# A change to a kernel

A Trainium2 kernel in Tile for eight cores. Each change is traced through the code before it is run; then its result is given, and at the end why.

## The inputs

From the reference program:

~~~python
D_MODEL = 2048
BATCH = 1
SEQ = 512
DEPTH = 2
CHUNK = 64
N_META = 16
D_A = D_MODEL // 2
CONV_WIDTH = 31
H_B = 8
DH_B = D_MODEL // (2 * H_B)
D_C = D_MODEL // 8
H_IDX = 16
D_IDX = 64
TOPK_MAX = 256
Q_BLOCK = 128
N_BUCKETS = 32
MAX_DISTANCE = 128
D_MIX_EVEN = D_A + H_B * DH_B
EVEN_SPLITS = (D_A, D_A, D_A, H_B * DH_B, D_C, H_B * DH_B, H_IDX * D_IDX, D_IDX, H_IDX)
P_EVEN = sum(EVEN_SPLITS)
H_C = 16
DK_C = D_MODEL // H_C
DV_C = D_MODEL // H_C
D_REC = H_C * DK_C
N_EVEN = (DEPTH + 1) // 2
N_ODD = DEPTH // 2
RMS_EPS = 1e-6
LN_EPS = 1e-5
NEG_INF = -1e30
kernel_name = 'chunk_causal_hybrid_conv_dsa_hgrn2'
_drawn_inputs = setup_float32
def setup_float32(seed: int = 0) -> dict:
    key = jax.random.key(0)
    ks = jax.random.split(key, 20)
    nrm = lambda k, shape, s: jax.random.normal(k, shape, jnp.float32) * s
    return {
        'x': nrm(ks[0], (BATCH, SEQ, D_MODEL), 1.0),
        'meta_tokens': nrm(ks[1], (N_META, D_MODEL), 1.0),
        'norm_gain': 1.0 + nrm(ks[2], (DEPTH, D_MODEL), 0.02),
        'final_norm_gain': 1.0 + nrm(ks[3], (D_MODEL,), 0.02),
        'rel_bias_table': nrm(ks[4], (N_BUCKETS, H_B), 0.5),
        'w_in_even': nrm(ks[5], (N_EVEN, D_MODEL, P_EVEN), D_MODEL ** -0.5),
        'conv_w': nrm(ks[6], (N_EVEN, CONV_WIDTH, D_A), CONV_WIDTH ** -0.5),
        'conv_b': nrm(ks[7], (N_EVEN, D_A), 0.01),
        'conv_ln_gain': 1.0 + nrm(ks[8], (N_EVEN, D_A), 0.02),
        'conv_ln_bias': nrm(ks[9], (N_EVEN, D_A), 0.01),
        'kv_norm_gain': 1.0 + nrm(ks[10], (N_EVEN, D_C), 0.02),
        'w_uk': nrm(ks[11], (N_EVEN, H_B, D_C, DH_B), D_C ** -0.5),
        'w_uv': nrm(ks[12], (N_EVEN, H_B, D_C, DH_B), D_C ** -0.5),
        'w_out_even': nrm(ks[13], (N_EVEN, D_MIX_EVEN, D_MODEL), D_MIX_EVEN ** -0.5),
        'w_in_odd': nrm(ks[14], (N_ODD, D_MODEL, 4 * D_REC), D_MODEL ** -0.5),
        'lb_logits': nrm(ks[15], (DEPTH, D_REC), 0.1),
        'rec_norm_gain': 1.0 + nrm(ks[16], (N_ODD, D_REC), 0.02),
        'w_out_odd': nrm(ks[17], (N_ODD, D_REC, D_MODEL), D_REC ** -0.5),
    }
def setup_float32(seed=0):
    import zlib
    import numpy as np
    out = dict(_drawn_inputs(seed))
    spreads = {}
    factors = {'norm_gain': 2.893,
     'final_norm_gain': 8.64,
     'conv_b': 8.0,
     'conv_ln_gain': 31.73,
     'conv_ln_bias': 58.231,
     'kv_norm_gain': 8.0,
     'lb_logits': 8.0,
     'rec_norm_gain': 25.773}
    for name, (base, spread) in spreads.items():
        noise = np.random.default_rng([zlib.crc32(name.encode()), seed]).standard_normal(out[name].shape)
        drawn = base * np.exp(spread * noise) if base else spread * noise
        out[name] = __import__('jax').numpy.asarray(drawn.astype(out[name].dtype))
    for name, factor in factors.items():
        out[name] = (out[name] * factor).astype(out[name].dtype)
    return out
def setup_inputs():
    return {k: jnp.asarray(v).astype(jnp.bfloat16) for k, v in setup_float32(0).items()}
~~~

## The kernel

This version passes the check below. Parts that the changes do not touch are left out, as marked.

~~~python
import math
import ml_dtypes
import numpy as np
import concourse.bass as bass
from concourse.libnrt import PhysicalAddress, get_dma_mask_from_physical, logical_to_physical_core_id
from concourse import mybir
BF = mybir.dt.bfloat16
F32 = mybir.dt.float32
ALU = mybir.AluOpType
ACT = mybir.ActivationFunctionType
AX = mybir.AxisListType
T = 528
D = 2048
NJ = 66
ALLAX = ("core_a", "core_b", "hbm")
NEG = -1.0e30
MARK = -3.0e38
VLEN = 656
HALF = ((0, 272), (272, 256))
def input_shard_spec():
    return {
        "conv_w": (None, None, ALLAX),
# ... lines 23 to 32 left out
def _bucket(rel):
    nb, max_exact = 16, 8
    ret = np.where(rel > 0, nb, 0)
    n = np.abs(rel)
    nf = np.maximum(n, 1).astype(np.float32)
    large = max_exact + (
        np.log(nf / np.float32(max_exact)) / np.float32(math.log(128 / max_exact)) * np.float32(nb - max_exact)
    ).astype(np.int32)
    large = np.minimum(large, nb - 1)
    return ret + np.where(n < max_exact, n, large)
def _chunk(t):
    return np.where(t < 16, 0, 1 + (t - 16) // 64)
class _Consts:
    def __init__(self):
        self.cols = []
        self.at = {}
        self.n = 0
    def add(self, name, a):
        full = np.zeros((128, a.shape[1]), np.float32)
        full[: a.shape[0]] = a
        self.at[name] = (self.n, a.shape[0], a.shape[1])
        self.cols.append(full)
        self.n += a.shape[1]
    def array(self):
        return np.concatenate(self.cols, 1)
# ... lines 58 to 97 left out
def kernel(tc, ins, outs):
    nc = tc.nc
    G = [list(range(8))]
    pid = nc.partition_id()
    V, S, P, PE = nc.vector, nc.scalar, nc.gpsimd, nc.tensor
# ... lines 103 to 107 left out
    vtab = nc.dram_tensor("vtab_own", [8, VLEN], BF)
    def dbg(name, ap, shape, dt):
        if not DBG:
            return
        d = nc.dram_tensor("dbg_" + name, shape, dt)
        dma(out=d[:], in_=ap)
# ... lines 114 to 117 left out
    wiv = ins["w_in_odd"][0].rearrange("(k p) n -> p k n", p=128)
    def gather(cc_pool_dst, src, pat):
        with tc.collective(replica_groups=G, shared_outs=[cc_pool_dst], sems=1) as cc:
            inc = cc.remote_dma_broadcast_einops(cc_pool_dst, src, remote_sem=cc.sems[0], repeat=pat)
            cc.wait_inc(cc.sems[0], inc, acquire=[cc_pool_dst])
    def a2a(dst, src):
        with tc.collective(replica_groups=G, shared_outs=[dst], sems=1) as cc:
            inc = cc.remote_dma_broadcast_einops(dst, src, remote_sem=cc.sems[0], rearrange="R p S f -> S p R f")
            cc.wait_inc(cc.sems[0], inc, acquire=[dst])
    per = tc.sbuf_pool(name="per", bufs=1)
    per_p = per.__enter__()
    ar_cm = tc.sbuf_pool(name="arena", bufs=1)
    ar = ar_cm.__enter__()
    def A(name, shape, dt, off):
        return ar.tile(shape, dt, name=name, offset=off)
# ... lines 133 to 136 left out
    def wide():
        return psw.tile([128, 2, 512], F32, name="wide", tag="wide")
    def one():
        return pso.tile([128, 512], F32, name="one", tag="one")
    def oneb():
        return pso.tile([128, 1024], BF, name="oneb", tag="one")
    cbt = per_p.tile([128, cb.n], BF, name="cbt")
    cft = per_p.tile([128, cf.n], F32, name="cft")
    def B(name, rows=None, lo=0, hi=None):
        o, r, n = cb.at[name]
        return cbt[: (rows or r), o + lo : o + (n if hi is None else hi)]
    def F(name, rows=None, lo=0, hi=None):
        o, r, n = cf.at[name]
        return cft[: (rows or r), o + lo : o + (n if hi is None else hi)]
    mh = per_p.tile([128, 8], F32, name="mh")
    pv = per_p.tile([128, 64], F32, name="pv")
    wout1 = per_p.tile([128, 16, 256], BF, name="wout1")
    win2 = [None] * 4
    h = per_p.tile([128, 2, T], F32, name="h")
    rh1 = per_p.tile([128, T], F32, name="rh1")
    rs1 = per_p.tile([128, 8], F32, name="rs1")
    hg = [per_p.tile([128, 2, n], BF, name=f"hg{i}") for i, (_, n) in enumerate(HALF)]
    def rstd_cols(ss, n, scale, eps, pool, nm, eng=None):
        v = pool.tile([128, 8], F32, name=nm + "_v")
        r = pool.tile([128, 8], F32, name=nm + "_r")
        (eng or V).tensor_scalar(v[:, :n], ss, scale, eps, ALU.mult, ALU.add)
        P.tensor_tensor(r[:, :n], v[:, :n], mh[:, :n], ALU.pow)
        return r
    def bcast_hl(cols, m, pool, nm):
        hl = pool.tile([128, m, 2], BF, name=f"{nm}_hl")
        V.tensor_copy(hl[:, :, 0], cols)
        V.tensor_tensor(hl[:, :, 1], cols, hl[:, :, 0], ALU.subtract)
        return hl
    def bcast_row(hl, m, pool, nm):
        pt = oneb()
        PE.transpose(pt[: 2 * m, :128], hl[:].rearrange("p a b -> p (a b)"), B("id"))
        rw = pool.tile([2 * m, 128], BF, name=f"{nm}_rw")
        S.copy(rw[:], pt[: 2 * m, :128])
        return rw
    def bcast_mm(dsts, rw, m):
        for j, o in enumerate(dsts):
            PE.matmul(o, B("pair", 2 * m, lo=j, hi=j + 1).to_broadcast([2 * m, 128]), rw[:, : o.shape[-1]], start=True, stop=True)
    def bcast(dsts, cols, m, pool, nm):
        bcast_mm(dsts, bcast_row(bcast_hl(cols, m, pool, nm), m, pool, nm), m)
    man = tc.manual_schedule()
    man.__enter__()
    with tc.sbuf_pool(name="l0", bufs=1) as l0:
        warm = l0.tile([1, 8], F32, name="warm")
        sso = l0.tile([128, 8], F32, name="sso")
        ub = l0.tile([128, 30 + T], BF, name="ub")
# ... lines 187 to 192 left out
        prow0 = l0.tile([16, 128], BF, name="prow0")
        prow = l0.tile([36, 128], BF, name="prow")
        prow2 = l0.tile([10, 128], BF, name="prow2")
        NP = {"g0": 0}
# ... lines 197 to 200 left out
        def prm(name, ap, rows, eng=nc.gpsimd):
            NP[name] = 16 + cur[0]
            if cur[0] < 36:
                eng.dma_start(out=prow[cur[0] : cur[0] + rows], in_=ap)
            else:
                eng.dma_start(out=prow2[cur[0] - 36 : cur[0] - 36 + rows], in_=ap)
            cur[0] += rows
# ... lines 208 to 212 left out
        def pc(name, i=0):
            return pv[:, NP[name] + i : NP[name] + i + 1]
# ... lines 215 to 234 left out
        def load_wm(si):
            base = (0, 1024, 3072, 4352, 2048)[si]
            dma(out=wm[:, si], in_=w1v[:, :, bass.ds(pid * 128 + base, 128)])
# ... lines 238 to 245 left out
        def spin(n):
            po_ = one()
            for _ in range(n):
                PE.matmul(po_[:, :256], B("id"), cbt[:, 0:256], start=True, stop=True)
# ... lines 250 to 255 left out
        cwh = l0.tile([128, 31], F32, name="cwh")
        lnq = l0.tile([128, 2], F32, name="lnq")
# ... lines 258 to 260 left out
        xoT = l0.tile([128, 16, 66], BF, name="xoT")
# ... lines 262 to 268 left out
        def xtrans_half(n, half):
            pt = oneb()
            for k in range(8):
                kk = 8 * half + k
                PE.transpose(pt[:, 128 * k : 128 * k + 128], xt[n][:, 128 * kk : 128 * kk + 128], B("id"))
            dst = xT[:, 8 * half : 8 * half + 8, 16 + 128 * n : 144 + 128 * n]
            (S.copy if half == 0 else V.tensor_copy)(dst, pt[:].rearrange("p (a b) -> p a b", b=128))
        def xtrans(n):
            if n < 4:
                xtrans_half(n, 0)
                xtrans_half(n, 1)
            else:
                pt = oneb()
                for k in range(16):
                    PE.transpose(pt[:, 16 * k : 16 * k + 16], mt[:, 128 * k : 128 * k + 128], B("id", 16, hi=16))
                V.tensor_copy(xT[:, :, 0:16], pt[:, :256].rearrange("p (a b) -> p a b", b=16))
        gb_ = pv[:, 0:16].unsqueeze(2)
        rrall = l0.tile([128, 8], F32, name="rrall")
        dg = A("cdiag", [128, 31, 128], BF, 96128)
        def taps(lo, hi):
            for i in range(lo, hi):
                P.tensor_scalar(dg[:, i], B("id"), cwh[:, i : i + 1], 1.0, ALU.mult, ALU.mult)
        qbd = A("qbd", [128, 8, 2, 128], BF, 4096)
        gbc = gb_.to_broadcast([128, 16, 128])
        xog = l0.tile([128, 16, 66], BF, name="xog")
# ... lines 294 to 315 left out
        def qi_mm(half, hls=(0, 1)):
            if 0 in hls:
                pqs[half] = one()
            pq = pqs[half]
            t0 = 16 + 256 * half
            for hl in hls:
                for k in range(16):
                    PE.matmul(
                        pq[:, :256], wqi_hl[:, hl, k], xT[:, k, t0 : t0 + 256], start=(hl == 0 and k == 0), stop=(hl == 1 and k == 15)
                    )
        qsend = A("qsend", [128, 8, 2, 64], BF, 0)
        def qi_out(half):
            js = slice(32 * half, 32 * half + 32)
            pqv = pqs[half][:, :256].rearrange("p (j r) -> p r j", r=8)
            S.copy(qsend[:, :, 0, js], pqv)
            V.tensor_tensor(qsend[:, :, 1, js], pqv, qsend[:, :, 0, js], ALU.subtract)
        xn = A("xn", [128, 16, T], BF, 79232)
        def norm(k0, k1):
            for k in range(k0, k1):
                if k % 4 == 3:
                    S.activation(xn[:, k], xT[:, k], ACT.Copy, scale=pc("g0", k))
                else:
                    V.tensor_scalar(xn[:, k], xT[:, k], pc("g0", k), None, ALU.mult)
# ... lines 339 to 350 left out
        def project(si, halves=(0, 1), o=None, ks=range(16)):
            o = o or wide()
            for half in halves:
                for k in ks:
                    PE.matmul(
                        o[:, half, :264], wm[:, si, k], xn[:, k, 264 * half : 264 * half + 264], start=(k == 0), stop=(k == 15)
                    )
            return o
        def v2(ap):
            return ap.rearrange("p (a b) -> p a b", a=2)
        def scaled(dst, o):
            V.tensor_tensor(v2(dst), o[:, :, :264], v2(rh0[:]), ALU.mult)
        kw = l0.tile([66, 80], F32, name="kw")
        kn = l0.tile([66, 64], F32, name="kn")
        khl = l0.tile([66, 2, 2, 64], BF, name="khl")
        kmine = l0.tile([128, 132], BF, name="kmine")
# ... lines 367 to 371 left out
        wev = l0.tile([66, 2, 8], F32, name="wev")
# ... lines 373 to 384 left out
        rh0 = l0.tile([128, T], F32, name="rh0")
        tv = l0.tile([128, T], F32, name="tv", tag="tf32", bufs=2)
        kall = l0.tile([128, 8, 132], BF, name="kall")
        wsg = l0.tile([128, 8], F32, name="wsg")
        wab = l0.tile([128, 8], F32, name="wab")
        with tc.collective(replica_groups=G, shared_outs=[kall[:], qrecv[:], rrall[:]], sems=3) as cc:
            i2 = cc.remote_dma_broadcast_einops(rrall[:], rso[:, 0:1], remote_sem=cc.sems[2], repeat="R p f -> S p (R f)")
            cc.wait_inc(cc.sems[2], i2, acquire=[rrall[:]])
            i0 = cc.remote_dma_broadcast_einops(
                qrecv[:], qsend[:].rearrange("p a b c -> p a (b c)"), remote_sem=cc.sems[0], rearrange="R p S f -> S p R f"
# ... lines 395 to 398 left out
            P.tensor_copy(wm[:, 2, 0, 0:1], kmine[:, 0:1])
            cc.wait_inc(cc.sems[0], i0, acquire=[qrecv[:]])
            cc.wait_inc(cc.sems[1], i1, acquire=[kall[:]])
        rr0_hl = bcast_hl(rrall[:], 8, l0, "rr0")
        pgv = project(0, (0,))
# ... lines 404 to 413 left out
        tab = l0.tile([32, 8], BF, name="tab")
# ... lines 415 to 417 left out
        wuk = l0.tile([128, 2, 128], BF, name="wuk")
# ... lines 419 to 422 left out
        wuv = l0.tile([128, 8, 2, 128], BF, name="wuv")
# ... lines 424 to 428 left out
        def load_win(si):
            dma(out=win2[si][:], in_=wiv[:, :, bass.ds(pid * 256 + 2048 * si, 256)])
# ... lines 431 to 434 left out
        th = l0.tile([128, T], F32, name="th", tag="tf32", bufs=2)
# ... lines 436 to 468 left out
        m8 = l0.tile([128, 128], F32, name="m8")
        def topk_rounds(lo, hi):
            for it in range(lo, hi):
                a = work[it % 2] if it else score
                b_ = work[(it + 1) % 2]
                V.max(out=m8[:, 8 * it : 8 * it + 8], in_=a[:])
                if it < 15:
                    V.match_replace(out=b_[:], in_to_replace=m8[:, 8 * it : 8 * it + 8], in_values=a[:], imm_value=MARK)
# ... lines 477 to 485 left out
        craw = l0.tile([66, 256], F32, name="craw")
        ssc = l0.tile([128, 8], F32, name="ssc")
        junk2 = l0.tile([66, 256], BF, name="junk2")
# ... lines 489 to 492 left out
        cn = l0.tile([66, 256], BF, name="cn")
# ... lines 494 to 498 left out
        vt = l0.tile([8, VLEN], BF, name="vt")
# ... lines 500 to 502 left out
        WB = [144 + 128 * b for b in range(4)]
        bst = [A(f"bst{b}", [128, WB[b] + 8], BF, 27200 + (0, 320, 896, 1728)[b]) for b in range(4)]
        bias = [l0.tile([128, WB[b]], BF, name=f"bias{b}") for b in range(4)]
        bstm = l0.tile([16, 24], BF, name="bstm")
        biasm = l0.tile([16, 16], BF, name="biasm")
        def vap(j0, nj, w):
            return bass.AP(vtab, 520 - 8 * j0, [[VLEN, 8], [-8, nj], [1, w]])
# ... lines 510 to 512 left out
        def conv_half(half):
            for i in range(31):
                PE.matmul(pcv[:, half, :264], dg[:, i], ub[:, i + 264 * half : i + 264 * half + 264], start=(i == 0), stop=(i == 30))
        qT = l0.tile([128, T], BF, name="qT")
# ... lines 517 to 519 left out
        wukT = l0.tile([128, 256], BF, name="wukT")
# ... lines 521 to 523 left out
        cmine = l0.tile([128, 132], BF, name="cmine")
# ... lines 525 to 531 left out
        call = l0.tile([128, 8, 132], BF, name="call")
        with tc.collective(replica_groups=G, shared_outs=[call[:]], sems=1) as cc:
            inc = cc.remote_dma_broadcast_einops(call[:], cmine[:], remote_sem=cc.sems[0], repeat="R p f -> S p R f")
            cc.wait_inc(cc.sems[0], inc, acquire=[call[:]])
        cT = A("cT", [128, 2, T], BF, 8192)
        cv = call[:].rearrange("p r (a j) -> p a j r", a=2)
# ... lines 538 to 548 left out
        with tc.collective(replica_groups=G, shared_outs=[qlat[:]], sems=1) as cc:
# ... lines 550 to 552 left out
            P.tensor_copy(win2[1][:, 0, 0:1], gsend[:, 0, 0, 0:1])
            cc.wait_inc(cc.sems[0], inc, acquire=[qlat[:]])
        load_win(1)
        for a in range(2):
            S.copy(cT[:, a].rearrange("p (j r) -> p j r", r=8), cv[:, a])
        conv_half(1)
        uc = l0.tile([128, T], BF, name="uc")
        uq = l0.tile([128, T], BF, name="uq")
        S.activation(v2(uc[:]), pcv[:, :, :264], ACT.Identity, bias=pc("cb"))
        S.activation(uq[:], uc[:], ACT.Square)
        stt = l0.tile([128, 10], F32, name="stt")
        P.memset(stt[:], 0.0)
        ga = l0.tile([128, T], BF, name="ga")
        tga = l0.tile([128, T], BF, name="tga")
        grv = qlat[:].rearrange("p h (a j) -> p h a j", a=2)
        qpk = A("qpk", [128, 2, 5, 128], BF, 38400)
        for a in range(2):
# ... lines 570 to 572 left out
            V.tensor_copy(qpk[:, a, 4, 0:16].rearrange("p (h j) -> p h j", h=8), grv[:, :, a, 0:2])
        pp2 = oneb()
        PE.transpose(pp2[:, :10], prow2[:], B("id", 10, hi=10))
        V.tensor_copy(pv[:, 52:62], pp2[:, :10])
        lbd = per_p.tile([128, 2], F32, name="lbd")
        V.tensor_tensor(lbd[:], pv[:, NP["lb"] : NP["lb"] + 2], pv[:, NP["lb"] + 2 : NP["lb"] + 4], ALU.subtract)
        lbt = per_p.tile([128, 2], F32, name="lbt")
        S.activation(lbt[:], lbd[:], ACT.Tanh, scale=0.5)
        fsc = per_p.tile([128, 2], F32, name="fsc")
        fbi = per_p.tile([128, 2], F32, name="fbi")
        fmn = per_p.tile([128, 2], F32, name="fmn")
# ... lines 584 to 589 left out
        thr = l0.tile([128, 1], F32, name="thr")
        cand = l0.tile([128, 128], F32, name="cand")
# ... lines 592 to 594 left out
        nm = l0.tile([128, 264], BF, name="nm")
        V.scalar_tensor_tensor(nm[:], score[:], thr[:], B("causal"), ALU.is_lt, ALU.max)
        cs = A("cs", [128, 5, 256], BF, 10304)
        def latent_rows(n0, n1):
            for n in range(n0, n1):
                rows = min(128, T - 128 * n)
                pt = oneb()
                for a in range(2):
                    PE.transpose(pt[:rows, 128 * a : 128 * a + 128], cT[:, a, 128 * n : 128 * n + rows], B("id"))
                S.copy(cs[:rows, n], pt[:rows, :256])
        pgb = project(3, (0,), None, range(8))
        latent_rows(0, 2)
# ... lines 607 to 609 left out
        for n in range(5):
            rows, t0 = (16, 0) if n == 0 else (128, 16 + 128 * (n - 1))
            PE.matmul(pst[:rows, n : n + 1], uc[:, t0 : t0 + rows], B("ones", hi=1), start=True, stop=True)
            PE.matmul(pst[:rows, 5 + n : 6 + n], uq[:, t0 : t0 + rows], B("ones", hi=1), start=True, stop=True)
        S.copy(stt[:, 1:5], pst[:, 1:5])
        S.copy(stt[:, 6:10], pst[:, 6:10])
        S.copy(stt[:16, 0:1], pst[:16, 0:1])
        S.copy(stt[:16, 5:6], pst[:16, 5:6])
        sta = l0.tile([128, 8, 10], F32, name="sta")
        for b in range(4):
            P.tensor_copy(bias[b][:], bst[b][:, bass.ds(7 - pid, WB[b])])
        P.tensor_copy(biasm[:], bstm[:, bass.ds(7 - pid, 16)])
        with tc.collective(replica_groups=G, shared_outs=[sta[:]], sems=1) as cc:
            inc = cc.remote_dma_broadcast_einops(sta[:], stt[:], remote_sem=cc.sems[0], repeat="R p f -> S p R f")
            P.tensor_copy(win2[0][:, 0, 0:1], stt[:, 0:1])
            P.tensor_copy(win2[2][:, 0, 0:1], stt[:, 0:1])
            cc.wait_inc(cc.sems[0], inc, acquire=[sta[:]])
        load_win(0)
        load_win(2)
        def norm_stats():
            sts = l0.tile([128, 10], F32, name="sts")
            V.tensor_reduce(sts[:], sta[:].rearrange("p r n -> p n r"), AX.X, ALU.add)
            V.tensor_scalar(sts[:], sts[:], 1.0 / 1024, None, ALU.mult)
            mu2 = l0.tile([128, 5], F32, name="mu2")
            V.tensor_tensor(mu2[:], sts[:, 0:5], sts[:, 0:5], ALU.mult)
            V.tensor_tensor(mu2[:], sts[:, 5:10], mu2[:], ALU.subtract)
            V.tensor_scalar(mu2[:], mu2[:], 0.0, None, ALU.max)
            return sts, rstd_cols(mu2[:], 5, 1.0, 1e-5, l0, "rln")
        lnx = l0.tile([128, T], F32, name="lnx", tag="tf32", bufs=2)
        lns = l0.tile([128, T], BF, name="lns")
        amine = l0.tile([128, T], BF, name="amine")
        aall = A("aall", [128, 8, T], BF, 96128)
        def norm_cols(sts, rln):
            rm = l0.tile([128, 10], F32, name="rm")
            V.tensor_copy(rm[:, 0:5], rln[:, :5])
            V.tensor_tensor(rm[:, 5:10], sts[:, 0:5], rln[:, :5], ALU.mult)
            return bcast_hl(rm[:], 10, l0, "ln")
        def norm_apply(rw):
            prm_, p16 = wide(), one()
            pr2, pm2 = prm_[:, 0], prm_[:, 1]
            dst = [p16[:, :16]] + [pr2[:, 128 * n : 128 * n + 128] for n in range(4)]
            dst += [p16[:, 16:32]] + [pm2[:, 128 * n : 128 * n + 128] for n in range(4)]
            bcast_mm(dst, rw, 10)
            for t0, n_, pa_, pb_ in ((16, 512, pr2, pm2), (0, 16, p16[:, :16], p16[:, 16:32])):
                tsl = slice(t0, t0 + n_)
                V.tensor_tensor(lnx[:, tsl], uc[:, tsl], pa_, ALU.mult)
                V.tensor_tensor(lnx[:, tsl], lnx[:, tsl], pb_, ALU.subtract)
            P.tensor_scalar(lnx[:], lnx[:], lnq[:, 0:1], lnq[:, 1:2], ALU.mult, ALU.add)
        def norm_post():
            S.activation(lns[:], lnx[:], ACT.Tanh, scale=2.0)
            V.scalar_tensor_tensor(lns[:], lns[:], 1.0, lnx[:], ALU.add, ALU.mult)
        def amine_():
            V.tensor_tensor(amine[:], lns[:], ga[:], ALU.mult)
        oT = A("oT", [128, 2, 8, 66], BF, 58240)
        pend = {}
        def geom(b):
            return (16, 16, biasm) if b < 0 else (128, WB[b], bias[b])
        def att_qk(b, bank):
            rows, W, bs = geom(b)
            pieces = [(0, W)] if W <= 512 else [(0, 264), (264, 264)]
            for i, (s0, w) in enumerate(pieces):
                o = bank[:rows, i, :w]
                for a in range(2):
                    PE.matmul(o, qpk[:, a, b if b >= 0 else 4, :rows], cT[:, a, s0 : s0 + w], start=(a == 0), stop=False)
                PE.matmul(o, B("id", rows, hi=rows), bs[:rows, s0 : s0 + w], start=False, stop=(b < 0))
            pend[b] = (bank, pieces)
        def att_mask(b):
            rows, W, bs = geom(b)
            bank, pieces = pend[b]
            for i, (s0, w) in enumerate(pieces) if b >= 0 else ():
                for hf in range(2):
                    PE.matmul(
                        bank[:rows, i, :w].rearrange("p (j r) -> p j r", r=8)[:, :, 4 * hf : 4 * hf + 4],
                        B(f"sel{hf}", lo=128 * b, hi=128 * b + 128),
                        nm[:].rearrange("p (r j) -> p j r", r=4)[:, s0 // 8 : (s0 + w) // 8],
                        start=False,
                        stop=(hf == 1),
                    )
        def att_exp(b):
# ... lines 689 to 692 left out
            mx = l0.tile([128, 1], F32, name="mx", bufs=3)
            V.tensor_reduce(mx[:rows], lv, AX.XY, ALU.max, negate=True)
            pr = l0.tile([128, W], BF, name=f"pr{b}")
            sm = l0.tile([128, 1], F32, name="sm", bufs=5)
# ... lines 697 to 700 left out
        def att_scale(b):
            rows, W, pr, sm = pend[b]
            rr = l0.tile([128, 1], F32, name="rr", bufs=2)
            V.reciprocal(rr[:rows], sm[:rows])
            V.tensor_scalar(pr[:rows, :W], pr[:rows, :W], rr[:rows], None, ALU.mult)
        def att_t(b):
            rows, W, pr, sm = pend[b]
            ns = (W + 127) // 128
            pt = oneb()
            for n in range(ns):
                w = min(128, W - 128 * n)
                PE.transpose(pt[:w, 128 * n : 128 * n + rows], pr[:rows, 128 * n : 128 * n + w], B("id", rows, hi=rows))
            pT = l0.tile([128, 5, 128], BF, name="pT", bufs=5)
            if ns > 1:
                S.copy(pT[:, : ns - 1, :rows], pt[:, : 128 * (ns - 1)].rearrange("p (a b) -> p a b", b=128)[:, :, :rows])
            V.tensor_copy(pT[:16, ns - 1, :rows], pt[:16, 128 * (ns - 1) : 128 * (ns - 1) + rows])
            pend[b] = (rows, W, ns, pT)
        def att_pv(b):
# ... lines 719 to 721 left out
            for a in range(2):
                for n in range(ns):
# ... lines 724 to 730 left out
                    )
            (S.copy if b in (1, 3) else V.tensor_copy)(
                oT[:, :, :, j0 : j0 + nj],
                po[:, :256].rearrange("p (a q) -> p a q", a=2)[:, :, :rows].rearrange("p a (h j) -> p a h j", h=8),
            )
        JH = ((0, 34), (34, 32))
        ball = [A(f"ball{i}", [128, 8, 8 * nj], BF, (104576, 83456)[i]) for i, (_, nj) in enumerate(JH)]
        bmine = [l0.tile([128, 8, nj], BF, name=f"bmine{i}") for i, (_, nj) in enumerate(JH)]
        def att_out(i):
            j0, nj = JH[i]
            pbo = one()
            for hh in range(8):
                for a in range(2):
                    PE.matmul(
                        pbo[:, nj * hh : nj * hh + nj], wuv[:, hh, a], oT[:, a, hh, j0 : j0 + nj], start=(a == 0), stop=(a == 1)
                    )
            V.scalar_tensor_tensor(
                bmine[i][:], pbo[:, : 8 * nj].rearrange("p (h j) -> p h j", h=8), 0.5, gbr[:, :, j0 : j0 + nj], ALU.mult, ALU.mult
            )
# ... lines 750 to 763 left out
        gbz = l0.tile([128, T], F32, name="gbz", tag="tf32", bufs=2)
        gbt = l0.tile([128, T], BF, name="gbt")
# ... lines 766 to 798 left out
        gbr = A("gbr", [128, 8, 66], BF, 26144)
        with tc.collective(replica_groups=G, shared_outs=[gbr[:], aall[:]], sems=2) as cc:
            i1 = cc.remote_dma_broadcast_einops(gbr[:], gbs[:], remote_sem=cc.sems[1], rearrange="R p S f -> S p R f")
            i0 = cc.remote_dma_broadcast_einops(aall[:], amine[:], remote_sem=cc.sems[0], repeat="R p f -> S p R f")
            cc.wait_inc(cc.sems[1], i1, acquire=[gbr[:]])
            cc.wait_inc(cc.sems[0], i0, acquire=[aall[:]])
        wout2 = A("wout2", [128, 16, 256], BF, 30208)
        with tc.collective(replica_groups=G, shared_outs=[ball[0][:], ball[1][:]], sems=2) as cc:
            incs = []
            for i, bs_ in enumerate(((0, 1, -1), (2, 3))):
# ... lines 809 to 813 left out
                incs.append(
                    cc.remote_dma_broadcast_einops(
                        ball[i][:], bmine[i][:].rearrange("p a b -> p (a b)"), remote_sem=cc.sems[i], repeat="R p f -> S p R f"
                    )
                )
            for i in range(2):
                cc.wait_inc(cc.sems[i], incs[i], acquire=[ball[i][:]])
        hsum = A("hsum", [128, 2, T], BF, 79232)
        hallp = [A("hall0", [128, 8, 2, 272], BF, 112256), A("hall1", [128, 8, 2, 256], BF, 120960)]
        NST = (3, 2)
        hsa = [per_p.tile([128, 8, NST[i]], F32, name=f"hsa{i}") for i in range(2)]
        hst = [per_p.tile([128, NST[i]], F32, name=f"hst{i}") for i in range(2)]
# ... lines 826 to 840 left out
        def y_post(i):
            t0, n = HALF[i]
            for a in range(2):
                V.tensor_tensor(h[:, a, t0 : t0 + n], pys[i][:, a, :n], h[:, a, t0 : t0 + n], ALU.add)
                S.activation(hg[i][:, a], h[:, a, t0 : t0 + n], ACT.Copy, scale=pc("g1", a))
            for a in range(2):
                S.activation(hsum[:, a, t0 : t0 + n], h[:, a, t0 : t0 + n], ACT.Square)
        def y_stats(i):
            pss = one()
            for q, (c0, w) in enumerate(((0, 16), (16, 128), (144, 128)) if i == 0 else ((272, 128), (400, 128))):
                for a in range(2):
                    PE.matmul(pss[:w, q : q + 1], hsum[:, a, c0 : c0 + w], B("ones", hi=1), start=(a == 0), stop=(a == 1))
            if i == 0:
                V.tensor_copy(hst[0][:16, 0:1], pss[:16, 0:1])
                V.tensor_copy(hst[0][:, 1:3], pss[:, 1:3])
            else:
                V.tensor_copy(hst[1][:], pss[:, 0:2])
        def y_send(i, between):
            with tc.collective(replica_groups=G, shared_outs=[hallp[i][:], hsa[i][:]], sems=2) as cc:
                i1 = cc.remote_dma_broadcast_einops(hallp[i][:], hg[i][:], remote_sem=cc.sems[1], repeat="R p a f -> S p R a f")
                between()
                i0 = cc.remote_dma_broadcast_einops(hsa[i][:], hst[i][:], remote_sem=cc.sems[0], repeat="R p f -> S p R f")
                cc.wait_inc(cc.sems[1], i1, acquire=[hallp[i][:]])
                cc.wait_inc(cc.sems[0], i0, acquire=[hsa[i][:]])
        def y_rstd(i):
            c0 = (0, 3)[i]
            n = NST[i]
            hsr = per_p.tile([128, n], F32, name=f"hsr{i}")
            V.tensor_reduce(hsr[:], hsa[i][:].rearrange("p r n -> p n r"), AX.X, ALU.add)
            hsv = per_p.tile([128, n], F32, name=f"hsv{i}")
            V.tensor_scalar(hsv[:], hsr[:], 1.0 / D, 1e-6, ALU.mult, ALU.add)
            P.tensor_tensor(rs1[:, c0 : c0 + n], hsv[:], mh[:, :n], ALU.pow)
# ... lines 873 to 875 left out
        def mid0():
            y_mm(1, 0)
            y_stats(0)
            y_mm(1, 1)
            y_post(1)
        y_send(0, mid0)
        y_rstd(0)
    with tc.sbuf_pool(name="l1", bufs=1) as l1:
        LT = (272, 256)
        X0 = (16, 0)
        CH = ((1, 2), (3, 4))
        N = 256
# ... lines 888 to 891 left out
        vvs = [A(f"vv{c}", [128, 256], BF, 106752 + 512 * c) for c in range(5)]
        h2s = [A(f"h2{i}", [128, 2, 256], F32, (38400, 58240)[i]) for i in range(2)]
        zfs = [A(f"zg{i}f", [128, 2, 256], BF, 60288 + 1024 * i) for i in range(2)]
        sq2 = [A("sq20", [128, 2, 256], BF, 40448), l1.tile([128, 2, 256], BF, name="sq21")]
        osend = [l1.tile([128, 2, 256], BF, name=f"osend{i}") for i in range(2)]
        oall = [A("oall0", [128, 8, 512], BF, 0)]
        PIECE = {n: 1024 * j for j, n in enumerate(("qin", "kst", "xl64", "xl32", "xl16", "ql", "kl", "ks"))}
        def pt_(nm, i):
            return A(f"{nm}{i}", [128, 2, N], BF, 79232 + 8192 * i + PIECE[nm])
        def b_(i):
            return bcs[i][:, :, 16:272] if i == 0 else bcs[i][:, :, 1:257]
        def prev_(i):
            lo = 15 if i == 0 else 0
            return bcs[i][:, :, lo : lo + 256].rearrange("p h (c l) -> p h c l", l=128)[:, :, :, 0:1]
        def k_(i):
            return kks[i][:, :, X0[i] : X0[i] + N]
        def q_(i):
            return qqs[i][:, :, X0[i] : X0[i] + N]
        def seg(i, si, hd, o):
            n = LT[i]
            for k in range(16):
                PE.matmul(
                    o[:, hd], win2[si][:, k, 128 * hd : 128 * hd + 128], hallp[i][:, k // 2, k % 2], start=(k == 0), stop=(k == 15)
                )
        def seg_tile(i):
            return wide()[:, :, : LT[i]]
        def rows(i, between):
# ... lines 919 to 922 left out
            pa = one()
            dst = [pa[:, 0:128], pa[:, 128:256]]
            if i == 0:
                dst = [pa[:, 256:272]] + dst
            bcast_mm(dst, rw, m)
            t0 = HALF[i][0]
            if i == 0:
# ... lines 930 to 932 left out
        def scale_tokens(i, o):
            t0, n = HALF[i]
            z = l1.tile([128, 2, n], F32, name=f"z{i}", tag="z", bufs=4)
            V.tensor_tensor(z[:], o, rh1[:, t0 : t0 + n].unsqueeze(1).to_broadcast([128, 2, n]), ALU.mult)
            return z
        def tanh_of(i, z):
            th_ = l1.tile([128, 2, LT[i]], BF, name=f"th{i}", tag="th", bufs=3)
            S.activation(th_[:], z[:], ACT.Tanh)
            return th_
        def silu_q(i, z, th_):
            V.scalar_tensor_tensor(qqs[i][:], th_[:], 1.0, z[:], ALU.add, ALU.mult)
        def silu_g(i, z, th_):
            V.scalar_tensor_tensor(ggs[i][:], th_[:], 1.0, z[:], ALU.add, ALU.mult)
        def forget(i, z):
            n = LT[i]
            S.activation(z[:], z[:], ACT.Tanh)
            for hd in range(2):
                V.tensor_scalar(z[:, hd], z[:, hd], fsc[:, hd : hd + 1], fbi[:, hd : hd + 1], ALU.mult, ALU.add)
            P.tensor_scalar(kks[i][:], z[:], -1.0, 1.0, ALU.mult, ALU.add)
            lf = l1.tile([128, 2, n], F32, name=f"lf{i}")
            S.activation(lf[:], z[:], ACT.Ln)
            return lf
        def running(i, lf):
            if i == 1:
                V.tensor_copy(bcs[1][:, :, 0:1], bcs[0][:, :, 271:272])
            for hd in range(2):
                o = bcs[i][:, hd] if i == 0 else bcs[i][:, hd, 1:257]
                V.tensor_tensor_scan(
                    o, lf[:, hd], lf[:, hd], 0.0 if i == 0 else bcs[1][:, hd, 0:1], ALU.add, ALU.bypass
                )
        def seg_v(c):
            i = 0 if c < 3 else 1
            rows_, c0 = (16, 0) if c == 0 else (128, (0, 16, 144, 0, 128)[c])
            pvv = one()
            for k in range(16):
                PE.matmul(
                    pvv[:rows_, :256], hallp[i][:, k // 2, k % 2, c0 : c0 + rows_], win2[2][:, k], start=(k == 0), stop=(k == 15)
                )
            S.activation(vvs[c][:rows_], pvv[:rows_, :256], ACT.Copy, scale=rs1[:rows_, c : c + 1])
        fac = [dict(), dict()]
        def dtile(i):
            return l1.tile([128, 2, N], F32, name=f"dl{i}", tag="dl", bufs=4)
        def etile(i, nm):
            return l1.tile([128, 2, N], BF, name=f"{nm}{i}", tag="e", bufs=7)
        def level_exp(i, L, eng):
            d = dtile(i)
            bl = b_(i).rearrange("p h (n l) -> p h n l", l=2 * L)
            ref = bl[:, :, :, L - 1 : L].to_broadcast([128, 2, N // (2 * L), L])
            dv = d[:].rearrange("p h (n l) -> p h n l", l=2 * L)
            eng.tensor_tensor(dv[:, :, :, :L], ref, bl[:, :, :, :L], ALU.subtract)
            eng.tensor_tensor(dv[:, :, :, L:], bl[:, :, :, L:], ref, ALU.subtract)
            e = etile(i, "el")
            S.activation(e[:], d[:], ACT.Exp)
            fac[i][L] = e
        def level_mul(i, L):
            e = fac[i][L]
            xl = pt_(f"xl{L}", i)
            ev, xv, kv_, qv_ = (t.rearrange("p h (n l) -> p h n l", l=2 * L) for t in (e[:], xl[:], k_(i), q_(i)))
            V.tensor_tensor(xv[:, :, :, :L], ev[:, :, :, :L], kv_[:, :, :, :L], ALU.mult)
            V.tensor_tensor(xv[:, :, :, L:], ev[:, :, :, L:], qv_[:, :, :, L:], ALU.mult)
            fac[i][L] = (xl, xl)
# ... lines 994 to 1007 left out
        def leaf_mul(i):
            e1, e2 = fac[i]["e"]
            ql, kl = pt_("ql", i), pt_("kl", i)
            V.tensor_tensor(ql[:], q_(i), e1[:], ALU.mult)
            V.tensor_tensor(kl[:], k_(i), e2[:], ALU.mult)
            fac[i]["leaf"] = (kl, ql)
        def carry_exp(i, eng):
# ... lines 1015 to 1032 left out
            dd_ = l1.tile([128, 2, 2], F32, name=f"dd_{i}")
            eng.tensor_tensor(dd_[:].unsqueeze(3)[:, :, :nk], last[:, :, :nk], prev_(i)[:, :, :nk], ALU.subtract)
            dec = l1.tile([128, 2, 2], F32, name=f"dec{i}")
            S.activation(dec[:, :, :nk], dd_[:, :, :nk], ACT.Exp)
            fac[i]["eq"], fac[i]["ek"], fac[i]["dec"] = eq, ek, dec
            if i == 0:
                dm = l1.tile([128, 2, 16], F32, name="dm")
                eng.tensor_tensor(dm[:], bcs[0][:, :, 15:16].to_broadcast([128, 2, 16]), bcs[0][:, :, 0:16], ALU.subtract)
                em = l1.tile([128, 2, 16], BF, name="em")
                S.activation(em[:], dm[:], ACT.Exp)
                fac[0]["em"] = em
        def carry_mul(i):
            qin = pt_("qin", i)
            V.tensor_tensor(qin[:], q_(i), fac[i]["eq"][:], ALU.mult)
            fac[i]["qin"] = qin
        kmt = l1.tile([128, 2, 16], BF, name="km")
        kms = l1.tile([16, 256], BF, name="kms")
        def keys_mul(i):
            n = (256, 128)[i]
            kst = pt_("kst", i)
            V.tensor_tensor(kst[:, :, :n], k_(i)[:, :, :n], fac[i]["ek"][:, :, :n], ALU.mult)
            if i == 0:
                V.tensor_tensor(kmt[:], kks[0][:, :, 0:16], fac[0]["em"][:], ALU.mult)
            fac[i]["kst"] = kst
        def state_keys(i):
            nk = (2, 1)[i]
            kst = fac[i]["kst"]
            pkt_ = oneb()
            for hd in range(2):
                for c in range(nk):
                    PE.transpose(
                        pkt_[:, 256 * hd + 128 * c : 256 * hd + 128 * c + 128], kst[:, hd, 128 * c : 128 * c + 128], B("id")
                    )
            if i == 0:
                for hd in range(2):
                    PE.transpose(pkt_[:16, 512 + 128 * hd : 640 + 128 * hd], kmt[:, hd], B("id"))
                S.copy(kms[:], pkt_[:16, 512:768])
            ks = pt_("ks", i)
            S.copy(ks[:, :, : 128 * nk], pkt_[:, :512].rearrange("p (a b) -> p a b", a=2)[:, :, : 128 * nk])
            fac[i]["ks"] = ks
        sb = {}
        cur_ = [None]
        def states(i):
# ... lines 1076 to 1089 left out
            for c in cs_:
                new = l1.tile([128, 256], F32, name="state", bufs=2)
# ... lines 1092 to 1100 left out
                s_b = l1.tile([128, 256], BF, name=f"s_b{c}")
                S.copy(s_b[:], new[:])
                sb[c + 1] = s_b
                cur_[0] = new
        LV = (("lv64", 64), ("lv32", 32), ("lv16", 16), ("leaf", "leaf"))
        ams = [dict(), dict()]
        def scores(i):
            for nm_, key in LV:
# ... lines 1109 to 1115 left out
                am = l1.tile([128, 512], BF, name=f"am_{nm_}")
# ... lines 1117 to 1125 left out
        def values(i):
            pos[i] = [one(), one(), one()]
            for hd in range(2):
                po = pos[i][hd]
                hs_ = slice(128 * hd, 128 * hd + 128)
                for ci in range(2):
                    c = CH[i][ci]
                    tt = slice(128 * ci, 128 * ci + 128)
                    o = slice(256 * hd + 128 * ci, 256 * hd + 128 * ci + 128)
                    PE.matmul(po[:, tt], sb[c][:, hs_], fac[i]["qin"][:, hd, tt], start=True, stop=False)
                    for li, (nm_, key) in enumerate(LV):
                        PE.matmul(po[:, tt], vvs[c][:, hs_], ams[i][key][:, o], start=False, stop=(li == 3))
                o2s[hd] = l1.tile([128, 256], BF, name="o2", bufs=2)
                S.activation(o2s[hd][:], po[:, :256], ACT.Square)
        def sums(i, hd):
            for ci in range(2):
                PE.matmul(
                    pos[i][2][:, 2 * hd + ci : 2 * hd + ci + 1],
                    o2s[hd][:, 128 * ci : 128 * ci + 128],
                    B("ones", hi=1),
                    start=True,
                    stop=True,
                )
        rvs = [l1.tile([128, 4], F32, name=f"rv{i}") for i in range(2)]
        ros = [l1.tile([128, 4], F32, name=f"ro{i}") for i in range(2)]
        ons = l1.tile([128, 2, 256], F32, name="on")
        def rms_a(i, h0, h1):
            c = slice(2 * h0, 2 * h1)
            V.tensor_scalar(rvs[i][:, c], pos[i][2][:, c], 1.0 / 128, 1e-6, ALU.mult, ALU.add)
            P.tensor_tensor(ros[i][:, c], rvs[i][:, c], mh[:, c], ALU.pow)
            for hd in range(h0, h1):
                V.scalar_tensor_tensor(
                    ons[:, hd], ggs[i][:, hd, X0[i] : X0[i] + 256], pc("rg", hd), pos[i][hd][:, :256], ALU.mult, ALU.mult
                )
        def rms_row(i, h0, h1):
            m = 2 * (h1 - h0)
            nm_ = f"ro{i}{h0}"
            return bcast_row(bcast_hl(ros[i][:, 2 * h0 : 2 * h1], m, l1, nm_), m, l1, nm_)
        def rms_b(i, rw):
            pr_ = one()
            bcast_mm([pr_[:, 128 * j : 128 * j + 128] for j in range(4)], rw, 4)
            for hd in range(2):
                V.tensor_tensor(osend[i][:, hd], ons[:, hd], pr_[:, 256 * hd : 256 * hd + 256], ALU.mult)
        outv = out.rearrange("(n p) (r c) -> n p r c", p=128, r=8)
        st4 = [l1.tile([128, 2], F32, name=f"st4{i}") for i in range(2)]
        st4a = [l1.tile([128, 8, 2], F32, name=f"st4a{i}") for i in range(2)]
        fins = [l1.tile([128, 2, 256], BF, name=f"fin{i}") for i in range(2)]
        oallh = [A(f"oallh{a}", [128, 8, 256], BF, 8192 + 4096 * a) for a in range(2)]
        py2 = {}
        def y2_mm(i, a, ks):
            if ks[0] == 0:
                py2[i, a] = wide()[:, 0] if i == 0 else one()
            for k in ks:
                src_ = oall[0][:, k // 2, 256 * (k % 2) : 256 * (k % 2) + 256] if i == 0 else oallh[k % 2][:, k // 2]
                PE.matmul(
                    py2[i, a][:, :256], wout2[:, k, 128 * a : 128 * a + 128], src_, start=(k == 0), stop=(k == 15)
                )
        def y2_post(i, a):
            t0 = 16 + 256 * i
            V.tensor_tensor(h2s[i][:, a], py2[i, a][:, 0:256], h[:, a, t0 : t0 + 256], ALU.add)
            S.activation(zfs[i][:, a], h2s[i][:, a], ACT.Copy, scale=pc("gf", a))
            S.activation(sq2[i][:, a], h2s[i][:, a], ACT.Square)
        def y2_rows(i):
            pt = oneb()
            for q in range(2):
                for a in range(2):
                    PE.transpose(
                        pt[:, 256 * q + 128 * a : 256 * q + 128 * a + 128], zfs[i][:, a, 128 * q : 128 * q + 128], B("id")
                    )
            S.copy(fins[i][:].rearrange("p a b -> p (a b)"), pt[:, :512])
            ps = one()
            for q in range(2):
                for a in range(2):
                    PE.matmul(
                        ps[:, q : q + 1], sq2[i][:, a, 128 * q : 128 * q + 128], B("ones", hi=1), start=(a == 0), stop=(a == 1)
                    )
            V.tensor_copy(st4[i][:], ps[:, :2])
        def final_rstd(i):
            s4 = l1.tile([128, 2], F32, name=f"s4{i}")
            V.tensor_reduce(s4[:], st4a[i][:].rearrange("p r n -> p n r"), AX.X, ALU.add)
            return rstd_cols(s4[:], 2, 1.0 / D, 1e-6, l1, f"rsf{i}")
        def fall(i, q, n=256):
            return hallp[i][:].rearrange("p r a b -> p r (a b)")[:, :, 256 * q : 256 * q + n]
        def final(i, rsf, q):
            f = fall(i, q)
            V.tensor_scalar(f, f, rsf[:, q : q + 1], None, ALU.mult)
            dma(out=outv[2 * i + q], in_=f)
        of = seg_tile(0)
        seg(0, 1, 0, of)
        rows(0, lambda: seg(0, 1, 1, of))
        def gate1():
            P.tensor_copy(win2[3][:, 0, 0:1], hg[1][:, 0, 0:1])
            y_stats(1)
# ... lines 1219 to 1288 left out
        states(1)
        scores(1)
        seg(1, 3, 1, og1)
        zg1 = scale_tokens(1, og1)
        thg1 = tanh_of(1, zg1)
        silu_g(1, zg1, thg1)
        def to_first(cc, sends):
            for arm in tc.SwitchCoreId([mybir.EngineType.Pool]):
                rank = arm.logical % 8
                peers = [
                    PhysicalAddress.from_phys(logical_to_physical_core_id(arm.logical - rank + r, arm.node_id_4), node_id=arm.node_id_4)
                    for r in range(8)
                ]
                masks = [get_dma_mask_from_physical(p.phys, peers[0].phys) for p in peers]
                for i, q, n, src, sem in sends:
                    cc.remote_dma(
                        fall(i, q, n)[:, rank], src, remote_sem=sem, pid=peers[0].pnc, routing_id=peers[0].rid, dma_engine_mask=masks[rank]
                    )
                if rank == 0:
                    for i, q, n, src, sem in sends:
                        cc.wait_inc(sem, sum(bin(m).count("1") for m in masks), acquire=[fall(i, q, n)])
        KA, KB = range(0, 16, 2), range(1, 16, 2)
        def o_send(a):
            return cc.remote_dma_broadcast_einops(
                oallh[a][:], osend[1][:, a], remote_sem=cc.sems[a], repeat="R p f -> S p R f"
            )
        with tc.collective(replica_groups=G, shared_outs=[st4a[0][:], st4a[1][:], hallp[0][:], oallh[0][:], oallh[1][:], hallp[1][:]], sems=7) as cc:
            values(1)
            y2_mm(0, 0, range(0, 4))
            sums(1, 0)
            sums(1, 1)
            rms_a(1, 0, 2)
            y2_mm(0, 0, range(4, 16))
# ... lines 1322 to 1324 left out
            y2_post(0, 0)
            ia = o_send(0)
            ib = o_send(1)
            y2_mm(0, 1, range(4, 16))
            y2_post(0, 1)
            cc.wait_inc(cc.sems[0], ia, acquire=[oallh[0][:]])
            y2_rows(0)
            y2_mm(1, 0, KA)
            i0 = cc.remote_dma_broadcast_einops(st4a[0][:], st4[0][:], remote_sem=cc.sems[2], repeat="R p f -> S p R f")
            to_first(cc, [(0, 0, 512, fins[0][:].rearrange("p a b -> p (a b)"), cc.sems[3])])
            cc.wait_inc(cc.sems[1], ib, acquire=[oallh[1][:]])
            y2_mm(1, 1, KA)
            y2_mm(1, 0, KB)
            cc.wait_inc(cc.sems[2], i0, acquire=[st4a[0][:]])
            rsf0 = final_rstd(0)
            y2_post(1, 0)
            y2_mm(1, 1, KB)
            final(0, rsf0, 0)
            y2_post(1, 1)
            y2_rows(1)
            i0 = cc.remote_dma_broadcast_einops(st4a[1][:], st4[1][:], remote_sem=cc.sems[6], repeat="R p f -> S p R f")
            to_first(cc, [(1, q, 256, fins[1][:, q], cc.sems[4 + q]) for q in range(2)])
            final(0, rsf0, 1)
            cc.wait_inc(cc.sems[6], i0, acquire=[st4a[1][:]])
            rsf1 = final_rstd(1)
            final(1, rsf1, 0)
        final(1, rsf1, 1)
    man.__exit__(None, None, None)
    pso_cm.__exit__(None, None, None)
    psw_cm.__exit__(None, None, None)
    ar_cm.__exit__(None, None, None)
    per.__exit__(None, None, None)
DBG = False
~~~

## The check

Each version is built for the chip and then run in the instruction-level simulator with its race detector on. The run must end, and the outputs must be finite and agree with the reference within bounds. A version can fail by a data race, a semaphore race, a deadlock, NaN or inf, wrong values, a read of memory that it has not written, or a refusal by the build. The simulator fills memory that was never written with NaN and refuses most reads of bytes that still belong to an earlier tile. Tile gives a tile its slot at its first write; tiles of one tag take their slots in the order in which the code first writes them, while other ready work may be reordered; a deadlock over slots is found when the kernel is built.

## Change 1, to the kernel above

~~~diff
--- before.py
+++ after.py
@@ -1204,10 +1204,10 @@
             s4 = l1.tile([128, 2], F32, name=f"s4{i}")
             V.tensor_reduce(s4[:], st4a[i][:].rearrange("p r n -> p n r"), AX.X, ALU.add)
             return rstd_cols(s4[:], 2, 1.0 / D, 1e-6, l1, f"rsf{i}")
-        def fall(i, q, n=256):
-            return hallp[i][:].rearrange("p r a b -> p r (a b)")[:, :, 256 * q : 256 * q + n]
+        def hview(i):
+            return hallp[i][:].rearrange("p r a b -> p r (a b)")
         def final(i, rsf, q):
-            f = fall(i, q)
+            f = hview(i)[:, :, 256 * q : 256 * q + 256]
             V.tensor_scalar(f, f, rsf[:, q : q + 1], None, ALU.mult)
             dma(out=outv[2 * i + q], in_=f)
         of = seg_tile(0)
@@ -1292,7 +1292,7 @@
         zg1 = scale_tokens(1, og1)
         thg1 = tanh_of(1, zg1)
         silu_g(1, zg1, thg1)
-        def to_first(cc, sends):
+        def to_first(cc, i, sem):
             for arm in tc.SwitchCoreId([mybir.EngineType.Pool]):
                 rank = arm.logical % 8
                 peers = [
@@ -1300,19 +1300,22 @@
                     for r in range(8)
                 ]
                 masks = [get_dma_mask_from_physical(p.phys, peers[0].phys) for p in peers]
-                for i, q, n, src, sem in sends:
-                    cc.remote_dma(
-                        fall(i, q, n)[:, rank], src, remote_sem=sem, pid=peers[0].pnc, routing_id=peers[0].rid, dma_engine_mask=masks[rank]
-                    )
+                cc.remote_dma(
+                    hview(i)[:, rank, 0:512],
+                    fins[i][:].rearrange("p a b -> p (a b)"),
+                    remote_sem=sem,
+                    pid=peers[0].pnc,
+                    routing_id=peers[0].rid,
+                    dma_engine_mask=masks[rank],
+                )
                 if rank == 0:
-                    for i, q, n, src, sem in sends:
-                        cc.wait_inc(sem, sum(bin(m).count("1") for m in masks), acquire=[fall(i, q, n)])
+                    cc.wait_inc(sem, sum(bin(m).count("1") for m in masks), acquire=[hallp[i][:]])
         KA, KB = range(0, 16, 2), range(1, 16, 2)
         def o_send(a):
             return cc.remote_dma_broadcast_einops(
                 oallh[a][:], osend[1][:, a], remote_sem=cc.sems[a], repeat="R p f -> S p R f"
             )
-        with tc.collective(replica_groups=G, shared_outs=[st4a[0][:], st4a[1][:], hallp[0][:], oallh[0][:], oallh[1][:], hallp[1][:]], sems=7) as cc:
+        with tc.collective(replica_groups=G, shared_outs=[st4a[0][:], st4a[1][:], hallp[0][:], oallh[0][:], oallh[1][:], hallp[1][:]], sems=6) as cc:
             values(1)
             y2_mm(0, 0, range(0, 4))
             sums(1, 0)
@@ -1328,24 +1331,24 @@
             y2_mm(0, 1, range(4, 16))
             y2_post(0, 1)
             cc.wait_inc(cc.sems[0], ia, acquire=[oallh[0][:]])
+            to_first(cc, 0, cc.sems[3])
             y2_rows(0)
             y2_mm(1, 0, KA)
             i0 = cc.remote_dma_broadcast_einops(st4a[0][:], st4[0][:], remote_sem=cc.sems[2], repeat="R p f -> S p R f")
-            to_first(cc, [(0, 0, 512, fins[0][:].rearrange("p a b -> p (a b)"), cc.sems[3])])
             cc.wait_inc(cc.sems[1], ib, acquire=[oallh[1][:]])
             y2_mm(1, 1, KA)
             y2_mm(1, 0, KB)
             cc.wait_inc(cc.sems[2], i0, acquire=[st4a[0][:]])
             rsf0 = final_rstd(0)
+            final(0, rsf0, 0)
+            final(0, rsf0, 1)
             y2_post(1, 0)
             y2_mm(1, 1, KB)
-            final(0, rsf0, 0)
             y2_post(1, 1)
+            to_first(cc, 1, cc.sems[4])
             y2_rows(1)
-            i0 = cc.remote_dma_broadcast_einops(st4a[1][:], st4[1][:], remote_sem=cc.sems[6], repeat="R p f -> S p R f")
-            to_first(cc, [(1, q, 256, fins[1][:, q], cc.sems[4 + q]) for q in range(2)])
-            final(0, rsf0, 1)
-            cc.wait_inc(cc.sems[6], i0, acquire=[st4a[1][:]])
+            i0 = cc.remote_dma_broadcast_einops(st4a[1][:], st4[1][:], remote_sem=cc.sems[5], repeat="R p f -> S p R f")
+            cc.wait_inc(cc.sems[5], i0, acquire=[st4a[1][:]])
             rsf1 = final_rstd(1)
             final(1, rsf1, 0)
         final(1, rsf1, 1)
~~~

### Trace

1. The diff, hunk by hunk.
- `fall(i, q, n)` becomes `hview(i)`, a view of `hallp[i]` as [128, 8, 544] or [128, 8, 512]; `final` slices it.
- `to_first` takes `(cc, i, sem)` and does one `cc.remote_dma` of all of `fins[i]` per call, with one wait on rank 0 that acquires `hallp[i][:]`.
- The collective has `sems=6` in place of 7.
- `to_first(cc, 0, cc.sems[3])` now stands before `y2_rows(0)`; it stood after it and after the `st4a[0]` broadcast.
- `final(0, rsf0, 0)` and `final(0, rsf0, 1)` move up, directly behind `final_rstd(0)`.
- `to_first(cc, 1, cc.sems[4])` stands before `y2_rows(1)`; the `st4a[1]` broadcast moves from semaphore 6 to 5.

2. The view. `hallp[0]` is [128, 8, 2, 272], so `(a b)` is 544; `hallp[1]` gives 512. `hview(i)[:, rank, 0:512]` is [128, 512] for both. The source, `fins[i][:].rearrange("p a b -> p (a b)")`, is [128, 2·256] = [128, 512] BF. The shapes and dtypes agree. For i = 0 the old call was `fall(0, 0, 512)`, the same bytes. For i = 1 the two 256-column sends merge into one over columns 0 to 511. `final(i, rsf, q)` reads 256·q to 256·q + 255, so q = 0 and q = 1 lie within what was sent. This place is in order.

3. Semaphore indices. The printed uses are `sems[0]` and `sems[1]` in `o_send`, `sems[2]` for `st4a[0]`, `sems[3]` and `sems[4]` in `to_first`, `sems[5]` for `st4a[1]`. The largest is 5, so six suffice. Could two streams share one? `sems[5]` belonged to the second half of the old i = 1 send; that send is gone, so it counts only `st4a[1]`. `sems[4]` counts only the merged send. Three lines of this block are left out; no use by them is assumed.

4. The count on rank 0. Each of eight cores sends once with `dma_engine_mask=masks[rank]`, and rank 0 waits for `sum(bin(m).count("1") for m in masks)`. That is one send per core per semaphore, as it was for each old tuple. The sum still matches the sends.

5. Does the earlier Pool wait on rank 0 close a cycle? Rank 0 waits on `sems[3]` on Pool, in front of its `st4a[0]` broadcast. The peers' sends of `fins[0]` stand in front of their own `st4a[0]` broadcast and wait for `sems[2]`, so they need nothing that rank 0 has yet to issue: `ia` and `ib` were issued by rank 0 earlier. No cycle follows from the printed order. The same holds for i = 1 with `sems[4]` and `sems[5]`.

6. Destination reuse. May a peer write `hallp[0]` on rank 0 while rank 0 still reads it? The last readers of `hallp[0]` are the i = 0 `seg` and `seg_v` matmuls, which stand on TensorE in front of the matmuls that rank 0 needs before it can send its `osend[1]`. A peer reaches `to_first(cc, 0, ...)` after `cc.wait_inc(cc.sems[0], ia, ...)`, which counts rank 0's part too. TensorE matmuls complete in program order, by the Trainium skill's TensorE page, so those reads are over. For `hallp[1]` the later waits lie in between as well. This closes.

7. The source of the send: who writes `fins[0]` before `to_first(cc, 0, cc.sems[3])`? The declaration is `fins = [l1.tile([128, 2, 256], BF, name=f"fin{i}") for i in range(2)]`, two tiles with names of their own and no initial value. The only printed write is in `y2_rows`: `S.copy(fins[i][:].rearrange("p a b -> p (a b)"), pt[:, :512])`. The order in the new block is:
`cc.wait_inc(cc.sems[0], ia, ...)`, `to_first(cc, 0, cc.sems[3])`, `y2_rows(0)`.
So the send of all 1024 bytes per partition is traced when no instruction has written `fins[0]`.

8. Could a dependency still hold the send back until the copy? Dependencies come from the accesses already traced: a read waits for earlier writes. At `to_first(cc, 0, ...)` there is no earlier write of `fins[0]`, so there is nothing to wait for. The later `S.copy` sees an earlier read and is ordered behind it, the reverse of what the data needs. Nor can the scheduler swap them: in straight code, as here, a write traced later cannot become the producer of an earlier read.

9. Could an unseen line supply `fins[0]`? Three lines between `y2_mm(0, 0, range(4, 16))` and `y2_post(0, 0)` are left out, as is a part before `states(1)`. But `y2_rows(0)` needs `zfs[0]` for both a, and `zfs[0][:, 1]` is written by `y2_post(0, 1)`, printed two lines in front of the send. The rows therefore cannot have been produced earlier, and the printed `y2_rows(0)` is the producer.

10. The same for i = 1. `to_first(cc, 1, cc.sems[4])` follows `y2_post(1, 1)`, which writes `zfs[1]`, not `fins[1]`; the copy into `fins[1]` comes in `y2_rows(1)` behind it. All eight cores have the same order, so every send takes an unwritten source.

11. The moved finals. `final(0, rsf0, q)` needs `rsf0`, written just before, and `hallp[0]`, acquired on rank 0 by the `sems[3]` wait. VectorE scales `hallp[0]` in place in SBUF; bf16 with a [P, 1] F32 scalar column `rsf[:, q : q + 1]` keeps its old form. Both outputs go to `outv` rows 0 and 1. Only the contents of `hallp[0]` are bad.

12. Weighing. Views, indices, counts, the Pool waits and the reuse of `hallp` hold. The read of `fins[0]` before its first write is certain on every schedule and is met before the one of `fins[1]`. A tile gets its slot only at its first write, so the bytes the send would read have never been written as that tile: either memory filled with NaN or another tile's bytes. NaN in the output would only be the consequence, and a refusal at build for the same cause is a lesser possibility. The forecast is a failure by a read of memory never written.

Verdict before the run: it reads memory that it has not written, or goes out of bounds (chance of passing: 3 in 100).

### Result

The version read memory that it had not written, or went out of bounds.

~~~text
concourse.bass_interp.WorkerFailure: Worker process crashed during simulation: 2 (exit code 1), 3 (exit code 1), 7 (exit code 1)
Worker 2 raised RuntimeError: Attempt to read data for sbuf tensor fin0_1512 (id: 213) accessed memory that's potentially conflicting with
- xog_220 (line 293, id: 40)
- rso_v_411 (line 160, id: 47)
- rso_r_412 (line 161, id: 48)
~~~

## Trying a fix

Steps 7 and 10 found this fault. Worker 2's `fin0_1512` (id 213) is `fins[0]`, read by the send on bytes of the earlier `xog_220`, `rso_v_411` and `rso_r_412`. Each `to_first` must follow its own `y2_rows`; ahead of the broadcast, it keeps the merged early send.

~~~diff
--- before.py
+++ after.py
@@ -1332,6 +1332,6 @@
             y2_post(0, 1)
             cc.wait_inc(cc.sems[0], ia, acquire=[oallh[0][:]])
+            y2_rows(0)
             to_first(cc, 0, cc.sems[3])
-            y2_rows(0)
             y2_mm(1, 0, KA)
             i0 = cc.remote_dma_broadcast_einops(st4a[0][:], st4[0][:], remote_sem=cc.sems[2], repeat="R p f -> S p R f")
@@ -1346,6 +1346,6 @@
             y2_mm(1, 1, KB)
             y2_post(1, 1)
+            y2_rows(1)
             to_first(cc, 1, cc.sems[4])
-            y2_rows(1)
             i0 = cc.remote_dma_broadcast_einops(st4a[1][:], st4[1][:], remote_sem=cc.sems[5], repeat="R p f -> S p R f")
             cc.wait_inc(cc.sems[5], i0, acquire=[st4a[1][:]])
~~~

`S.copy` now writes all 512 columns of each `fins[i]` before its send is traced, so the send waits for the copy. No tile or semaphore is added. The remaining risks are the send standing before the `st4a` broadcast, the early `final(0, ...)` calls, and the acquire of all of `hallp[0]`, which includes 32 columns per rank that no send covers. No cycle follows from them, since peers' sends do not need rank 0's finals, so a pass is likely. Chance of passing: 86 in 100.

The patched version passed the check.

The pass bears out that the sends need their `y2_rows` in front of them. The patch cures the fault and adds no more order than the data needs (the patched version was not run on a chip). The merged send, six semaphores, early finals and sends ahead of the `st4a` broadcasts stay; only the place in front of `y2_rows` is given up. The two swaps were run together, so neither is proven alone.

## Why change 1 failed

Tile orders an access behind the conflicting accesses of the same tile that are traced before it, and the code order is the trace order. In straight code, as here, a write traced later is held behind an earlier read and can never supply it. Before the change, `y2_rows(0)` and `y2_rows(1)` stood in front of the sends, so each send waited for its `S.copy`.

On a chip the output would be wrong (not run): the code makes the DMA send stale bytes into core 0's `hallp`, and `final` scales those and stores them to `out`.

The trace in hindsight. Step 7 decided it, with the right cause; steps 8 to 10 support it.

Step 5 is false: "Rank 0 waits on `sems[3]` on Pool". By default `cc.wait_inc` executes nothing and holds no engine; later accesses of the `acquire=` buffers wait.

Step 6 is false for the same reason: "A peer reaches `to_first(cc, 0, ...)` after `cc.wait_inc(cc.sems[0], ia, ...)`". That line holds later accesses of `oallh[0]`, not a send of `fins[0]`. So the argument does not order the peers' writes into `hallp` behind core 0's reads, and what the collective's entry orders is not printed. The patched version passed with the race detector on, which reports no race there but does not make the argument right. The same step's "For `hallp[1]` the later waits lie in between as well" fails in the same way, and so does step 12 where it says that "the Pool waits and the reuse of `hallp` hold": these `cc.wait_inc` calls are no Pool waits, and the reuse was not shown.

Step 9 touches left-out lines, but its dependence on `zfs[0]` is printed.

To carry over. When a send, or any other read, is moved ahead of the helper that fills its source, check that the writes that supply all the bytes it reads are still traced before it: in straight code a dependency tracker finds no producer in a later write, and by default a declared `cc.wait_inc` on another buffer does not itself hold the send.
